# A change to a kernel

A Trainium2 kernel in raw Bass. Each change is traced through the code before it is run; then its result is given, and at the end why.

## The inputs

From the reference program:

~~~python
D_MODEL = 1024
BATCH = 1
SEQ = 256
DEPTH = 2
N_A = DEPTH // 2
N_B = DEPTH - N_A
CONV_W = 3
HEAD_DIM = 64
N_HEADS = D_MODEL // HEAD_DIM
N_KV_HEADS = 4
GROUP = N_HEADS // N_KV_HEADS
WINDOW = 128
BLOCK = 128
ROT_DIM = HEAD_DIM // 4
ROPE_THETA = 500000.0
D_FF = ((8 * D_MODEL // 3 + 255) // 256) * 256
EPS = 1e-6
NEG = -1e30
DEPTH_2 = 1
MLA_HEADS = 8
Q_LORA_RANK = 256
KV_LORA_RANK = 128
QK_NOPE_DIM = 64
QK_ROPE_DIM = 32
V_HEAD_DIM = 64
MLA_SCALE = (QK_NOPE_DIM + QK_ROPE_DIM) ** -0.5
Q_BLOCK = 128
RET_HEADS = 8
RET_HEAD_DIM = 64
RET_CHUNK = 128
D_MIX = MLA_HEADS * V_HEAD_DIM + RET_HEADS * RET_HEAD_DIM
D_FF_2 = 2816
ROPE_THETA_2 = 10000.0
IN_SIZES = (Q_LORA_RANK, KV_LORA_RANK, QK_ROPE_DIM,
            RET_HEADS * RET_HEAD_DIM, RET_HEADS * RET_HEAD_DIM,
            RET_HEADS * RET_HEAD_DIM, RET_HEADS * RET_HEAD_DIM)
D_IN = sum(IN_SIZES)
SPLIT_POINTS = tuple(int(s) for s in np.cumsum(IN_SIZES)[:-1])
_drawn_inputs = setup_inputs
def setup_inputs(seed=0):
    out = dict(first_inputs(seed))
    for name, value in second_inputs(seed + 1).items():
        if name != "x":
            out[name + "_2"] = value
    return out
def setup_inputs(seed=0):
    import zlib
    import numpy as np
    out = dict(_drawn_inputs(seed))
    spreads = {}
    factors = {'b_sinks': 4.022,
     'ffn1_norm_2': 8.0,
     'mix_norm_2': 7.213,
     'q_norm_2': 8.0,
     'kv_norm_2': 8.0,
     'ffn2_norm_2': 23.341}
    for name, (base, spread) in spreads.items():
        noise = np.random.default_rng([zlib.crc32(name.encode()), seed]).standard_normal(out[name].shape)
        drawn = base * np.exp(spread * noise) if base else spread * noise
        out[name] = __import__('jax').numpy.asarray(drawn.astype(out[name].dtype))
    for name, factor in factors.items():
        out[name] = (out[name] * factor).astype(out[name].dtype)
    return out
~~~

## The kernel

This version passes the check below. Parts that the changes do not touch are left out, as marked.

~~~python
import math
from contextlib import ExitStack
import numpy as np
import concourse.bass as bass
from concourse import mybir
F32 = mybir.dt.float32
F32R = mybir.dt.float32r
BF16 = mybir.dt.bfloat16
I32 = mybir.dt.int32
ALU = mybir.AluOpType
ACT = mybir.ActivationFunctionType
AX = mybir.AxisListType
P = 128
D = 1024
KT = D // P
SEQ = 256
EPS = 1e-6
NEG = -1e30
HEADS, KV_HEADS, HD = 16, 4, 64
PAIRS = HEADS // 2
ROT_HALF = 8
MLA_HEADS, NOPE, PE_DIM, QK = 8, 64, 32, 96
Q_RANK, KV_RANK = 256, 128
LATENT = Q_RANK + KV_RANK + PE_DIM
RET_HEADS, RHALF = 8, 32
MLA_SCALE = QK ** -0.5
# ... lines 27 to 54 left out
B_INDEX, C_INDEX, LAST = 2, 5, 7
# ... lines 56 to 58 left out
CONV = 67
# ... lines 60 to 104 left out
    for half in range(2):
# ... lines 106 to 426 left out
    for kt in range(3, 6):
# ... lines 428 to 435 left out
    for kt in range(6, 8):
# ... lines 437 to 460 left out
    for kt in range(5, 8):
        output(1, kt)
    step("tail", 1, B_INDEX)
def walk_latent(step, freed):
# ... lines 465 to 478 left out
    step("squares", 1, C_INDEX)
    refill(step, freed, 2)
    projects(0, 0)
    step("gain", 1, C_INDEX, 0)
    step("rest", 1, C_INDEX, 0)
    step("gain", 1, C_INDEX, 1)
    step("rest", 1, C_INDEX, 1)
# ... lines 486 to 559 left out
    for hd in range(3, 6):
        step("decay", hd)
# ... lines 562 to 611 left out
    for kt in range(4, 8):
        output(0, kt)
    step("tail", 0, C_INDEX)
    walk_join(step, 0, C_INDEX)
    for kt in range(4, 6):
        output(1, kt)
    refill(step, freed, 1)
    walk_prep(step, 0, C_INDEX + 1)
    for kt in range(6, 8):
        output(1, kt)
    step("tail", 1, C_INDEX)
    walk_join(step, 1, C_INDEX)
# ... lines 624 to 642 left out
def build(nc, x_in, opening_in, stream, consts_in, table_in, pos_in, posts_in, out):
    with ExitStack() as ctx:
        def sem(name):
            return ctx.enter_context(nc.semaphore(name))
        def rows2(name):
            return [sem(f"{name}{t}") for t in range(2)]
        at = [(nc.sbuf_base + 63) // 64 * 64]
        def place(name, shape, dt, offset=None):
            size = int(np.prod(shape[1:])) * (2 if dt == BF16 else 4)
            if offset is None:
                offset = at[0]
                at[0] += (size + 63) // 64 * 64
            assert offset + size <= nc.sbuf_usable_end, (name, offset + size)
            return nc.alloc_sbuf_tensor_at(name, shape, dt, offset=offset)
        raw = place("raw", [P, RAW * CHUNK], F32)
        w_high_at = at[0]
        w_high = place("w_high", [P, RING * CHUNK], F32R)
        w_low = place("w_low", [P, RING * CHUNK], F32R)
        xTh = [place(f"xTh{t}", [P, KT, P], F32R) for t in range(2)]
        xt_at = at[0]
        xTl = [place(f"xTl{t}", [P, KT, P], F32R) for t in range(2)]
# ... lines 664 to 669 stand in the diff
        stat = place("stat", [P, 64], F32)
        pos_i = place("pos_i", [P, 2], I32)
        trig = place("trig", [P, 8, 64], F32)
        decay_t = place("decay_t", [P, 8, 16], F32)
        mx = [place(f"mx{t}", [P, 16], F32) for t in range(2)]
        negm = [place(f"negm{t}", [P, 16], F32) for t in range(2)]
        lsum = [place(f"lsum{t}", [P, 16], F32) for t in range(2)]
        lrec = [place(f"lrec{t}", [P, 16], F32) for t in range(2)]
        gn = [place(f"gn{i}", [P, 4, 8], F32) for i in range(2)]
        nsink = place("nsink", [P, 16], F32)
        at[0] += (w_high_at - at[0]) % 512
        actT_at = at[0]
        aTh = [place(f"aTh{t}", [P, 2, P], F32R) for t in range(2)]
        aTl = [place(f"aTl{t}", [P, 2, P], F32R) for t in range(2)]
        latTh = place("latTh", [P, 3, P], F32R, actT_at)
        latTl = place("latTl", [P, 3, P], F32R, actT_at + 3 * P * 4)
        union = at[0]
# ... lines 687 to 691 left out
        cv = [place(f"cv{i}", [P, SEQ + 2], F32) for i in range(3)]
        yT = [place(f"yT{t}", [P, P], F32) for t in range(2)]
        first_w = place("first_w", [P, FIRST * CHUNK], F32)
        warm = place("warm", [P, 512], BF16)
        early = place("early", [P, EARLY * CHUNK], F32)
        at[0] = union
        qT = [place(f"qT{t}", [P, PAIRS, P], F32) for t in range(2)]
        qkv = [place(f"qkv{t}", [P, 1536], F32) for t in range(2)]
        kT = place("kT", [P, 2, SEQ], F32)
        x2h = [place(f"x2h{t}", [P, KT, P], F32R) for t in range(2)]
        x2l = [place(f"x2l{t}", [P, KT, P], F32R) for t in range(2)]
        sm = [place(f"sm{i}", [P, 4 * P + 4], F32) for i in range(2)]
        pr = [place(f"pr{i}", [P, 4 * P + 4], F32) for i in range(2)]
        prT = [place(f"prT{i}", [P, 4 * P], F32) for i in range(2)]
        xF = [place(f"xF{t}", [P, D], F32, union + 38 * 1024 + 4 * D * t) for t in range(2)]
        end_aTh = place("end_aTh", [P, 2, P], F32R, union + 34 * 1024)
# ... lines 708 to 719 stand in the diff
        mq_at = at[0]
# ... lines 721 to 727 stand in the diff
        rqk = [rqk_both[:, t, :] for t in range(2)]
        rv = [place(f"rv{t}", [P, 512], F32) for t in range(2)]
        p_at = at[0]
        mp = [place(f"mp{i}", [P, 2, SEQ], F32) for i in range(2)]
        latf = place("latf", [P, 3, P], F32, p_at)
        mpT_at = at[0]
        mpT = [place(f"mpT{i}", [P, 4 * P], F32) for i in range(2)]
        sd = [place(f"sd{i}", [P, 2, 2, SEQ], F32, p_at + i * 4096) for i in range(2)]
        yo = [place(f"yo{t}", [P, 512], F32, p_at + 2048 * t) for t in range(2)]
        ttmp = [place(f"ttmp{i}", [P, 2, 8, 16], F32, (p_at + 2048, p_at + 3072, mpT_at + 2048, mpT_at + 3072)[i]) for i in range(4)]
        late_ttmp = [place(f"late_ttmp{i}", [P, 2, 8, 16], F32, lat_at + 1024 * i) for i in range(4)]
        dm_at = [mq_at + 1536 * i for i in range(4)] + [mkT_at + 1536 * i for i in range(4)]
        dm = [place(f"dm{i}", [P, 3 * P], F32, dm_at[i]) for i in range(8)]
        dtmp = [place(f"dtmp{i}", [P, P], F32) for i in range(2)]
# ... lines 742 to 744 left out
        mask = consts[:, C_MASK:C_MASK + SEQ]
# ... lines 746 to 757 left out
        lrr = [stat[:, 20 + 2 * t:22 + 2 * t] for t in range(2)]
# ... lines 759 to 765 left out
        pD = [ctx.enter_context(nc.psum_tensor(f"pD{t}", [P, D], F32)) for t in range(2)]
        pG = [ctx.enter_context(nc.psum_tensor(f"pG{t}", [P, 512], F32)) for t in range(2)]
        pT = [ctx.enter_context(nc.psum_tensor(f"pT{t}", [P, 512], F32)) for t in range(2)]
# ... lines 769 to 776 left out
        h_loaded = rows2("h_loaded")
# ... lines 778 to 783 left out
        h_ready, ss_ready, r_ready = (rows2(n) for n in ("h_ready", "ss_ready", "r_ready"))
        pss_ready, pr_ready = (rows2(n) for n in ("pss_ready", "pr_ready"))
        hT_psum, hg_ready, xh_ready, xT_left, xT_right = (rows2(n) for n in ("hT_psum", "hg_ready", "xh_ready", "xT_left", "xT_right"))
        g_done0, d_done0 = sem("g_done0"), sem("d_done0")
        d_half = rows2("d_half")
        gate_ready, act_ready, actT_psum = (rows2(n) for n in ("gate_ready", "act_ready", "actT_psum"))
        cuT_ready, conv_done, ah_ready, aT_ready = (rows2(n) for n in ("cuT_ready", "conv_done", "ah_ready", "aT_ready"))
        halo_and_logs = sem("halo_and_logs")
        aB_ready, aF_moved = rows2("aB_ready"), rows2("aF_moved")
        hB_ready, hF_moved, hF_sent = sem("hB_ready"), rows2("hF_moved"), rows2("hF_sent")
        proj_done0 = sem("proj_done0")
        qkv_ready, rope_done, qkT_psum = rows2("qkv_ready"), sem("rope_done"), rows2("qkT_psum")
        kqT_act, kqT_dve = sem("kqT_act"), rows2("kqT_dve")
        s_done, sm_ready, p_ready, pn_ready = sem("s_done"), sem("sm_ready"), sem("p_ready"), sem("pn_ready")
        sink_set = sem("sink_set")
        pT_psum, pT_ready, pv_done = sem("pT_psum"), sem("pT_ready"), sem("pv_done")
# ... lines 800 to 807 stand in the diff
        rrope_done = rows2("rrope_done")
        rB_ready, rT_moved, rT_sent = sem("rB_ready"), sem("rT_moved"), sem("rT_sent")
        dm_exp, dm_ready = sem("dm_exp"), sem("dm_ready")
        rs_psum, sd_ready, rpv_done = sem("rs_psum"), sem("sd_ready"), sem("rpv_done")
        rgate, silu_ready = sem("rgate"), sem("silu_ready")
        gn_var, gn_r, gs_ready = sem("gn_var"), sem("gn_r"), sem("gs_ready")
        sq_ready, var_psum, ros_ready, yo_ready = sem("sq_ready"), sem("var_psum"), sem("ros_ready"), sem("yo_ready")
        catT_psum, cath_ready, catT_ready = sem("catT_psum"), rows2("cath_ready"), rows2("catT_ready")
        angles_ready, sincos_ready = sem("angles_ready"), sem("sincos_ready")
        pool_chain, ve_chain = sem("pool_chain"), sem("ve_chain")
        e_ready = sem("e_ready")
        def slot(c):
            return c % RING * CHUNK
        def split_count(c, shift=0):
# ... lines 822 to 828 left out
        def x_number(p, second=0):
            return p + second + (1 if p > B_INDEX else 0)
        def x_made(eng, t, number, halves=(0, 1)):
            for half in halves:
                eng.wait_ge((xT_left, xT_right)[half][t], number + 1)
# ... lines 834 to 839 left out
        def turned_h(t, p, half):
            if t == 1 and p == FFN3.index:
                return pD[1][:, 512 * half:512 * half + 512]
            return (pG, pT)[half][t][:]
        def act_parts(ph, t, b):
            return (end_aTh, end_aTl) if t and turned_in_product(ph, t, b) else (aTh[t], aTl[t])
        def gate_bank(ph, t, b):
            if beside(ph, t, b):
                return pG[1][:]
            return pD[t][:, 512:D] if ph.mixer and b == 0 else pG[t][:]
# ... lines 850 to 853 left out
        def turned_act(ph, t, b):
            if turned_by_pe(ph, t, b):
                return pT[t][:, 0:256].rearrange("p (k a r) -> p k a r", k=2, a=4)
# ... lines 857 to 874 left out
        def turned_bank(n, p):
            return pT[p][:] if n == SETS - 1 else pD[(0, 1, 0, 1, 1)[n]][:, 512 * p:512 * p + 512]
        def pv_bank(t, a):
            return pG[t][:] if a else pD[t][:, 0:512]
        def unit(x, n, p, extra):
            count, keys = heads_of(n)[3:]
            wide = P * keys + 1
            return x[p][:, 0:count * wide].rearrange("p (x k) -> p x k", x=count)[:, :, 0:wide - 1 + extra]
# ... lines 883 to 896 left out
        def x_bank(i, t):
            return pG[0][:] if (i, t) == (1, 0) else pD[t][:, 0:512]
# ... lines 899 to 975 left out
        def _(pool):
# ... lines 977 to 1032 left out
            def second_low(t, half, ph):
                if t and half:
                    low_right(t, x2h, x2l, x_number(B_INDEX, 1))
# ... lines 1036 to 1041 left out
            def parts(t, p, ph):
                low_right(t, xTh, xTl, x_number(p))
# ... lines 1044 to 1047 left out
            def rest(t, p, half, ph):
                if half:
                    low_right(t, xTh, xTl, x_number(p))
# ... lines 1051 to 1073 left out
            def rope(t, part, ph):
# ... lines 1075 to 1078 left out
                qk = qkv[t][:, (1024 if part else 256):(1536 if part else 1024)].rearrange("p (a f) -> p a f", f=HD)
                a, b = qk[:, :, 0:ROT_HALF], qk[:, :, ROT_HALF:2 * ROT_HALF]
                co, si = (rope1[:, t, i, :].unsqueeze(1).broadcast_to([P, n, ROT_HALF]) for i in range(2))
                tmp = [x[:, 0:n, :] for x in rtmp]
                pool.wait_ge(rope_done, 2 * (2 * part + t))
                pool.tensor_tensor(tmp[0], a, co, ALU.mult)
                pool.tensor_tensor(tmp[1], b, si, ALU.mult)
                pool.tensor_tensor(tmp[2], b, co, ALU.mult)
                link(pool.tensor_tensor(tmp[3], a, si, ALU.mult))
                pool.tensor_tensor(a, tmp[0], tmp[1], ALU.subtract).then_inc(rope_done, 1)
                pool.tensor_tensor(b, tmp[2], tmp[3], ALU.add).then_inc(rope_done, 1)
            def S(n, ph):
                for p in range(2):
                    if n == 0:
                        pool.wait_ge(tables_loaded, 48)
                    else:
                        pool.wait_ge(p_ready, exps_until(n - 1, p))
                    _, _, _, count, keys = heads_of(n)
                    pool.tensor_copy(unit(sm, n, p, 1)[:, :, P * keys:P * keys + 1],
# ... lines 1098 to 1109 stand in the diff
                pool.wait_ge(dm_exp, 3 * (hd + 1))
                pool.tensor_tensor(dm[hd][:, P:2 * P], dm[hd][:, P:2 * P], dtmp[hd % 2][:], ALU.mult).then_inc(dm_ready, 1)
            def GNvar(part, ph):
                g = gn[part]
                pool.wait_ge(gn_var, part + 1)
                pool.tensor_tensor(g[:, 3, :], g[:, 2, :], half_neg, ALU.pow).then_inc(gn_r, 1)
            def finish(ph):
                def weighted(t, cols):
                    return pool.tensor_tensor(hg[t][:, cols], h[t][:, cols], post[:, cols], ALU.mult)
                pool.wait_ge(post_loaded, 16 * (POST_NORMS + 1))
                for half in range(2):
                    pool.wait_ge(h_ready[0], 2 * FFN4.index + half + 1)
                    weighted(0, slice(512 * half, 512 * half + 512)).then_inc(end_weights, 1)
                pool.wait_ge(end_m, 1)
# ... lines 1124 to 1142 left out
        def _(sc):
            def split_high(c, static, shift):
# ... lines 1145 to 1151 left out
                sc.activation(w_high[:, slot(static):slot(static) + CHUNK], raw_of(static), ACT.Copy).then_inc(w_high_done, 1)
# ... lines 1153 to 1165 left out
            def square(t, p, half):
# ... lines 1167 to 1171 left out
                sc.activation(junk[t][:, cols], h[t][:, cols], ACT.Square, scale=D ** -0.5,
                              accum_out=ss[t][:, half:half + 1]).then_inc(ss_ready[t], 1)
            def high_part(t, high, n, half):
                sc.wait_ge(hg_ready[t], n + half + 1)
                sc.activation(high[t][:, 4 * half:4 * half + 4, :].rearrange("p k r -> p (k r)"),
                              hg[t][:, 512 * half:512 * half + 512], ACT.Copy).then_inc(xh_ready[t], 1)
# ... lines 1178 to 1186 left out
            def parts(t, p, ph):
                high_parts(t, xTh, 2 * x_number(p))
# ... lines 1189 to 1193 left out
            def gain(t, p, half, ph):
                high_part(t, xTh, 2 * x_number(p), half)
            def second(t, half, ph):
                high_part(t, x2h, 2 * x_number(B_INDEX, 1), half)
            def scaled(t, cols):
                return sc.activation(hg[t][:, cols], hg[t][:, cols], ACT.Copy, scale=rr[t])
            def finish(ph):
# ... lines 1201 to 1205 left out
                sc.activation(junk[1][:, third], h[1][:, third], ACT.Square, scale=D ** -0.5,
                              accum_out=ss[1][:, 1:2]).then_inc(ss_ready[1], 1)
                sc.wait_ge(h_ready[1], 2 * (LAST - 1) + 3)
                sc.activation(junk[1][:, fourth], h[1][:, fourth], ACT.Square, scale=D ** -0.5,
# ... lines 1210 to 1217 left out
            def weigh(t, k, half, ph):
                if k < POST_NORMS:
                    branch_done(sc, t, k, half)
                    cols = slice(512 * half, 512 * half + 512)
                    sc.activation(junk[t][:, cols], pD[t][:, cols], ACT.Square, scale=D ** -0.5,
# ... lines 1223 to 1227 left out
            def G(t, b, shift, ph):
# ... lines 1229 to 1237 left out
                sc.activation(gate[t][:], gate_bank(ph, t, b)[:, 0:256], ACT.Copy if ph.mixer else ACT.Silu,
                              scale=rr[t]).then_inc(gate_ready[t], 1)
            def T(t, b, shift, ph):
                if ph.mixer:
# ... lines 1242 to 1246 left out
                    sc.activation(cv[b % 3][:, 2 + P * t:2 + P * (t + 1)], pT[t][:, P:2 * P], ACT.Copy).then_inc(cuT_ready[t], 1)
# ... lines 1248 to 1251 left out
                    sc.activation(yT[t][:], cv[b % 3][:, P * t:P * t + P], ACT.Copy,
                                  scale=feats[:, CONV + 3 * b:CONV + 3 * b + 1]).then_inc(cuT_ready[t], 1)
                else:
# ... lines 1255 to 1260 left out
                    sc.activation(act_parts(ph, t, b)[0][:].rearrange("p k (a r) -> p k a r", a=4), turned_act(ph, t, b), ACT.Copy).then_inc(ah_ready[t], 1)
# ... lines 1262 to 1265 left out
            def Y(t, b, shift, ph):
                sc.wait_ge(conv_done[t], 3 * (b + 1))
                sc.activation(aTh[t][:, 0, :], yT[t][:], ACT.Copy).then_inc(ah_ready[t], 1)
            def proj(j, t, c, ph):
                if c == 3:
# ... lines 1271 to 1273 left out
                    src = pG[t][:] if j == 2 else pD[t][:, 512 * j:512 * j + 512]
                    sc.activation(qkv[t][:, 512 * j:512 * j + 512], src, ACT.Copy, scale=rr[t]).then_inc(qkv_ready[t], 1)
            def QKT(t, part, ph):
                if part == 0:
                    sc.wait_ge(qkT_psum[t], 1)
                    sc.activation(kT[:, :, P * t:P * (t + 1)], pD[t][:, 0:256].rearrange("p (a r) -> p a r", a=2),
                                  ACT.Copy).then_inc(kqT_act, 1)
            def E(n, ph):
# ... lines 1282 to 1292 left out
                if n == 0:
                    sc.wait_ge(angles_ready, 2)
                    sc.activation(lg_e, lg_ax, ACT.Exp, scale=-1.0).then_inc(e_ready, 1)
            def PT(n, p, ph):
# ... lines 1297 to 1299 left out
                sc.activation(prT[p][:], turned_bank(n, p), ACT.Copy).then_inc(pT_ready, 1)
            def AT(t, a, ph):
                sc.wait_ge(pv_done, 3 * a + (3 if t else 1))
                sc.activation(xTh[t][:, 4 * a:4 * a + 4, :].rearrange("p k r -> p (k r)"),
                              pv_bank(t, a), ACT.Copy).then_inc(aoh_ready[t], 1)
# ... lines 1305 to 1307 left out
            def copied(i, t):
                x_product(sc, i, t)
                if i == 0:
                    sc.wait_ge(r_ready[t], C_INDEX + 1)
                dst = [lat[t][:], rqk[t][:, 0:512], rqk[t][:, 512:1024], rv[t][:]][i]
                sc.activation(dst, x_bank(i, t)[:, 0:LATENT if i == 0 else 512], ACT.Copy, scale=rr[t]).then_inc(x_out[t], 1)
            def LAT(t, ph):
# ... lines 1315 to 1319 left out
                if t == 1:
                    sc.wait_ge(proj_done0, 7)
                sc.activation(latTh[:], latf[:], ACT.Copy).then_inc(lath_ready, 1)
            def U(t, ph):
                if t == 1:
                    sc.wait_ge(w_freed, C_U + 2)
                    sc.wait_ge(mT_psum, 2)
                else:
                    sc.wait_ge(proj_done0, 7)
                sc.wait_ge(lr_ready, t + 1)
                for half in range(2):
                    sc.activation(mq[:, 4 * half:4 * half + 4, :], (pG, pT)[half][0][:, 0:384].rearrange("p (a f) -> p a f", a=4),
                                  ACT.Copy, scale=lrr[t][:, 0:1]).then_inc(u_out, 1)
                if t == 1:
# ... lines 1334 to 1346 stand in the diff
                if v == 1:
                    sc.wait_ge(rrope_done[1], 1)
                sc.wait_ge(mmax_ready, v + 1)
                if v >= 2:
                    sc.wait_ge(mpT_psum, v - 1)
                for x in range(2):
                    hd = 2 * j + x
                    sc.activation(mp[v % 2][:, x, :], pG[v % 2][:, SEQ * x:SEQ * (x + 1)], ACT.Exp, bias=negm[t][:, hd:hd + 1],
                                  scale=MLA_SCALE, accum_out=lsum[t][:, hd:hd + 1]).then_inc(mp_ready, 1)
            def MPT(v, ph):
                sc.wait_ge(mpT_psum, v + 1)
                if v >= 2:
                    sc.wait_ge(mpv_done, v - 1)
                sc.activation(mpT[v % 2][:], pT[v % 2][:], ACT.Copy).then_inc(mpT_ready, 1)
            def decay(hd, ph):
                f, b = lg[:, hd:hd + 1], lg[:, 8 + hd:9 + hd]
                if hd == 0:
                    sc.wait_ge(halo_and_logs, 4)
                    sc.wait_ge(mT_psum, 4)
                if hd == 4:
                    sc.wait_ge(ms_psum, 8)
                if hd >= 2:
                    sc.wait_ge(dm_ready, hd - 1)
                sc.activation(dm[hd][:, P:3 * P], rel[:, 0:2 * P], ACT.Exp, scale=f).then_inc(dm_exp, 1)
                sc.activation(dtmp[hd % 2][:], rel[:, 2 * P:3 * P], ACT.Exp, scale=b).then_inc(dm_exp, 1)
                sc.activation(dm[hd][:, 0:P], rel[:, 3 * P:4 * P], ACT.Exp, scale=b).then_inc(dm_exp, 1)
            def gate_r(t, ph):
                x_product(sc, 4, t)
                sc.wait_ge(rB_ready, 2 * t + 2)
                sc.activation(rqk[t][:, 512:1024], pD[t][:, 0:512], ACT.Copy, scale=rr[t]).then_inc(rgate, 1)
# ... lines 1377 to 1380 left out
            def MAT(t, ph):
                x_product(sc, 4, t)
                sc.wait_ge(mpv_done, 4 * (t + 1))
                sc.activation(xTh[t][:, 0:4, :].rearrange("p k r -> p (k r)"), pD[t][:, 512:1024], ACT.Copy).then_inc(cath_ready[t], 1)
            def SQ(part, ph):
# ... lines 1386 to 1388 left out
                sc.activation(sq[part][:], pT[part][:], ACT.Square).then_inc(sq_ready, 1)
                sc.activation(roS[:, 2 * part:2 * part + 2, :].rearrange("p i r -> p (i r)"), pT[part][:], ACT.Copy).then_inc(ros_ready, 1)
            def RY(t, ph):
                sc.wait_ge(yo_ready, t + 1)
                sc.activation(xTh[t][:, 4:8, :].rearrange("p k r -> p (k r)"), yo[t][:], ACT.Copy).then_inc(cath_ready[t], 1)
# ... lines 1394 to 1397 left out
        def _(ve):
# ... lines 1399 to 1424 left out
            def gained_stage(t, a, b):
                cols = slice(P * a, P * b)
                src = xt[:, P * (2 * a + t * (b - a)):P * (2 * a + (t + 1) * (b - a))]
                g = feats[:, a:b].unsqueeze(2).broadcast_to([P, b - a, P])
                return ve.tensor_tensor(hg[t][:, cols].rearrange("p (k r) -> p k r", k=b - a), src.rearrange("p (k r) -> p k r", k=b - a),
                                        g, ALU.mult)
            def gained(t, col, half, src):
                g = feats[:, col + 4 * half:col + 4 * half + 4].unsqueeze(2).broadcast_to([P, 4, P])
                ve.tensor_tensor(hg[t][:, 512 * half:512 * half + 512].rearrange("p (k r) -> p k r", k=4),
                                 src.rearrange("p (k r) -> p k r", k=4), g, ALU.mult).then_inc(hg_ready[t], 1)
            def gained_spread(t, p, col, half):
# ... lines 1436 to 1438 left out
                g = feats[:, col + 4 * half:col + 4 * half + 4].unsqueeze(2).unsqueeze(3).broadcast_to([P, 4, 4, 32])
# ... lines 1440 to 1462 left out
            def parts(t, p, ph):
                low_left(t, xTh, xTl, x_number(p))
# ... lines 1465 to 1474 left out
            def rest(t, p, half, ph):
                if half == 0:
                    low_left(t, xTh, xTl, x_number(p))
            def second(t, half, ph):
                x_made(ve, t, x_number(B_INDEX), (half,))
                gained_half(t, B_INDEX, GAIN["q"], half)
            def second_low(t, half, ph):
                if half == 0:
                    low_left(t, x2h, x2l, x_number(B_INDEX, 1))
                elif t == 0:
                    ve.wait_ge(xh_ready[0], 2 * x_number(B_INDEX, 1) + 2)
# ... lines 1486 to 1488 left out
            def finish(ph):
# ... lines 1490 to 1494 left out
                for half, cols in enumerate((left, right)):
                    branch_done(ve, 0, k, half)
                    added(0, cols, pD[0][:, cols]).then_inc(h_ready[0], 1)
# ... lines 1498 to 1500 left out
                added(1, left, pD[1][:, left]).then_inc(h_ready[1], 1)
                ve.wait_ge(d_quarter, 1)
                added(1, right, pD[1][:, right]).then_inc(h_ready[1], 1)
                branch_done(ve, 1, k, 1)
                ve.wait_ge(h_ready[1], 2 * k + 2)
                added(1, fourth, pT[0][:, 0:256]).then_inc(h_ready[1], 1)
# ... lines 1507 to 1517 left out
            def tail(t, k, ph):
                if k < POST_NORMS:
                    ve.wait_ge(post_loaded, 16 * (k + 1))
                    for half in range(2):
                        cols = slice(512 * half, 512 * half + 512)
                        ve.wait_ge(pss_ready[t], 2 * k + half + 1)
                        chain(ve.tensor_tensor(hg[t][:, cols], pD[t][:, cols], post[:, cols], ALU.mult))
            def join(t, k, half, ph):
# ... lines 1526 to 1532 left out
                branch, factor = (hg, prr[t]) if k < POST_NORMS else (pD, 1.0 if k == C_INDEX else 0.5)
# ... lines 1534 to 1550 left out
            def T(t, b, shift, ph):
                n = ph.first_block + b + 1 + shift * (RING // (ph.cg + ph.kd))
                if ph.mixer:
# ... lines 1554 to 1562 left out
                    ve.tensor_tensor(yT[t][:], pT[t][:, 0:P], yT[t][:], ALU.mult).then_inc(conv_done[t], 1)
# ... lines 1564 to 1571 left out
            def rope(t, part, ph):
# ... lines 1573 to 1575 left out
                qk = qkv[t][:, 256:1024].rearrange("p (a f) -> p a f", f=HD)
                a, b = qk[:, :, 0:ROT_HALF], qk[:, :, ROT_HALF:2 * ROT_HALF]
                co, si = (rope1[:, t, i, :].unsqueeze(1).broadcast_to([P, 12, ROT_HALF]) for i in range(2))
# ... lines 1579 to 1583 left out
            def QKT(t, part, ph):
                ve.wait_ge(qkT_psum[t], 2 + part)
                src = pG[t][:] if part else pD[t][:, 512:1024]
                ve.tensor_copy(qT[t][:, 4 * part:4 * part + 4, :].rearrange("p a r -> p (a r)"), src).then_inc(kqT_dve[t], 1)
            def S(n, ph):
                t, _, _, count, keys = heads_of(n)
                ve.wait_ge(s_done, n + 1)
                for p in range(2):
# ... lines 1592 to 1594 left out
                    for x in range(count):
                        chain(ve.tensor_tensor_reduce(unit(sm, n, p, 0)[:, x, :], pT[p][:, P * keys * x:P * keys * (x + 1)],
                                                      mask[:, P * (1 - t):SEQ], HD ** -0.5, NEG, ALU.add, ALU.max,
# ... lines 1598 to 1600 left out
            def N(n, ph):
                t, _, _, count, keys = heads_of(n)
                for p in range(2):
# ... lines 1604 to 1607 left out
                    ve.tensor_tensor(unit(pr, n, p, 0), unit(pr, n, p, 0),
                                     lrec[t][:, cols].unsqueeze(2).broadcast_to([P, count, P * keys]), ALU.mult).then_inc(pn_ready, 1)
# ... lines 1610 to 1614 left out
            def LAT(t, ph):
                ve.wait_ge(latT_psum, t + 1)
                g = feats[:, GAIN_LAT:GAIN_LAT + 3].unsqueeze(2).broadcast_to([P, 3, P])
                ve.tensor_tensor(latf[:], pD[t][:, 512:896].rearrange("p (k r) -> p k r", k=3), g, ALU.mult).then_inc(latf_ready, 1)
                ve.wait_ge(lath_ready, t + 1)
                ve.tensor_tensor(latTl[:], latf[:], latTh[:].bitcast(F32), ALU.subtract).then_inc(latT_ready, 1)
            def RROPE(t, part, ph):
# ... lines 1622 to 1625 left out
                co, si = (x[:, t, :].rearrange("p (u f) -> p u f", u=2).unsqueeze(2).broadcast_to([P, 2, 8, 16]) for x in (cos2, sin2))
# ... lines 1627 to 1630 left out
                else:
                    rotate(x1, x2, co, si, [x[:] for x in ttmp]).then_inc(rrope_done[t], 1)
# ... lines 1633 to 1640 left out
            def rotate(x1, x2, co, si, tmp):
                products(x1, x2, co, si, tmp)
                return sums(x1, x2, tmp)
# ... lines 1644 to 1649 left out
                joined()
                chain(ve.tensor_tensor(x1, tmp[0], tmp[1], ALU.subtract))
                return ve.tensor_tensor(x2, tmp[2], tmp[3], ALU.add)
            def turns(t):
                return [x[:, t, 0:32:2] for x in (cos2, sin2)]
            def u_tmp():
                return [mpT[0][:, i * 128:i * 128 + 128].rearrange("p (a f) -> p a f", a=8) for i in range(4)]
            def KPE(t, ph):
                half = PE_DIM // 2
                if t == 0:
                    ve.wait_ge(sincos_ready, 2)
                else:
                    ve.wait_ge(x_out[1], 1)
                    ve.wait_ge(mT_psum, 2)
# ... lines 1664 to 1679 stand in the diff
                ve.wait_ge(ms_psum, v + 1)
                chain(ve.tensor_reduce(mx[t][:, 2 * j:2 * j + 2], pG[v % 2][:].rearrange("p (x k) -> p x k", x=2), AX.X, ALU.max,
                                       negate=True))
                joined()
                ve.tensor_scalar(negm[t][:, 2 * j:2 * j + 2], mx[t][:, 2 * j:2 * j + 2], MLA_SCALE, None, ALU.mult).then_inc(mmax_ready, 1)
            def MN(v, ph):
                t, j = v // 4, v % 4
                ve.wait_ge(mp_ready, 2 * (v + 1))
                chain(ve.reciprocal(lrec[t][:, 2 * j:2 * j + 2], lsum[t][:, 2 * j:2 * j + 2]))
                joined()
                ve.tensor_tensor(mp[v % 2][:], mp[v % 2][:], lrec[t][:, 2 * j:2 * j + 2].unsqueeze(2).broadcast_to([P, 2, SEQ]),
                                 ALU.mult).then_inc(mn_ready, 1)
            def VC(t, ph):
                ve.wait_ge(x_out[t], 4)
                chain(ve.tensor_reduce(gn[t][:, 0, :], rv[t][:].rearrange("p (a f) -> p a f", f=HD), AX.X, ALU.add))
                joined()
                ve.tensor_scalar(gn[t][:, 0, :], gn[t][:, 0, :], 1.0 / HD, None, ALU.mult).then_inc(vm_ready, 1)
            def RM(i, ph):
# ... lines 1698 to 1705 left out
                for jt in range(2):
                    for x in range(2):
                        ve.scalar_tensor_tensor(sd[i % 2][:, x, jt, :], pG[x][:, SEQ * jt:SEQ * (jt + 1)], HD ** -0.5,
                                                dm[2 * i + x][:, P * (1 - jt):P * (3 - jt)], ALU.mult, ALU.mult).then_inc(sd_ready, 1)
            def GNvar(part, ph):
                ve.wait_ge(var_psum, part + 1)
                ve.tensor_scalar(gn[part][:, 2, :], pT[0][:, 8 * part:8 * part + 8], EPS, None, ALU.add).then_inc(gn_var, 1)
            def GNout(part, ph):
                gated = rqk_both[:, :, 512 + 256 * part:768 + 256 * part].rearrange("p t (a f) -> p t a f", f=HD)
                r = gn[part][:, 3, :].rearrange("p (t a) -> p t a", t=2).unsqueeze(3).broadcast_to([P, 2, 4, HD])
# ... lines 1716 to 1723 left out
            def MAT(t, ph):
                ve.wait_ge(cath_ready[t], 1)
                ve.tensor_tensor(xTl[t][:, 0:4, :].rearrange("p k r -> p (k r)"), pD[t][:, 512:1024],
# ... lines 1727 to 1736 left out
        def _(pe):
# ... lines 1738 to 1773 left out
            def start(ph):
                pe.wait_ge(warm_ready, 1)
                for _ in range(WARM_UPS):
                    pe.matmul(pD[1][:, 0:512], warm[:, 0:P], warm[:], start=True, stop=True)
# ... lines 1778 to 1800 left out
            def G(t, b, shift, ph):
# ... lines 1802 to 1810 left out
                if not ph.mixer:
                    for i in range(ph.cg):
                        low_ready = None
                        if b == 0 and i % 2 == 0:
                            low_ready = high_made(t, x_number(ph.index), i // 2)
# ... lines 1816 to 1826 left out
                for kt in range(KT):
                    low_ready = None
                    if b == (1 if ph.mixer else 0) and kt % 4 == 0:
                        low_ready = high_made(t, x_number(ph.index), kt // 4)
# ... lines 1831 to 1846 left out
            def turn_act(t, b, ph):
                pe.wait_ge(act_ready[t], ph.first_block + b + 1)
                turned(pT[t][:, 0:P], act[t][:, 0:P])
                turned(pT[t][:, P:2 * P], act[t][:, P:2 * P]).then_inc(actT_psum[t], 1)
            def turn_gated(t, b, ph):
                pe.wait_ge(act_ready[t], ph.first_block + b + 1)
                turned(pT[t][:, 0:P], gate[t][:, 0:P])
                turned(pT[t][:, P:2 * P], act[t][:, 0:P]).then_inc(actT_psum[t], 1)
# ... lines 1855 to 1860 left out
            def Dn(t, b, shift, ph):
# ... lines 1862 to 1866 left out
                if not last:
                    for k in range(ph.kd):
# ... lines 1869 to 1871 left out
                        mm = chunk_passes([(pD[t][:, 512 * half:512 * half + 512], high[:, k, :], low[:, k, :], slot(c) + 512 * half, 512,
# ... lines 1873 to 1880 left out
                for k, half in order[:2] if ends else order:
# ... lines 1882 to 1884 left out
                    mm = three_passes(pD[t][:, 512 * half:512 * half + 512], high[:, k, :], low[:, k, :],
# ... lines 1886 to 1891 left out
                for quarter in (2, 3) if ends else ():
                    dst = pT[0][:, 0:256] if quarter == 3 else pD[1][:, 512:768]
# ... lines 1894 to 1900 left out
            def proj(j, t, c, ph):
                dst = pG[t][:] if j == 2 else pD[t][:, 512 * j:512 * j + 512]
                high, low = (x2h, x2l) if j else (xTh, xTl)
                low_ready = None
                if j == 2 and c == 0:
                    x_made(pe, t, x_number(B_INDEX, 1))
                elif j < 2 and c % 2 == 0:
                    low_ready = high_made(t, x_number(B_INDEX, j), c // 2)
# ... lines 1909 to 1915 left out
            def QKT(t, part, ph):
                pe.wait_ge(rope_done, 2 * (2 * part + t + 1))
                if part == 0:
                    for i in range(2):
                        mm = turned(pD[t][:, P * i:P * (i + 1)], qkv[t][:, 256 + P * i:256 + P * (i + 1)])
                    mm.then_inc(qkT_psum[t], 1)
                for i in range(4):
                    first = 512 + 512 * part + P * i
                    mm = turned((pG[t][:] if part else pD[t][:, 512:1024])[:, i * P:(i + 1) * P], qkv[t][:, first:first + P])
                mm.then_inc(qkT_psum[t], 1)
            def S(n, ph):
                t, a, first, count, keys = heads_of(n)
                if n == 0:
                    x_made(pe, 1, x_number(B_INDEX, 1))
# ... lines 1930 to 1936 left out
                for x in range(count):
                    for p in range(2):
                        part = slice(HD * p, HD * p + HD)
                        mm = pe.matmul(pT[p][:, P * keys * x:P * keys * (x + 1)], qT[t][part, 4 * a + first + x, :],
# ... lines 1941 to 1954 left out
            def PV(n, ph):
                t, a, first, count, keys = heads_of(n)
                turned_copied(n)
                for kt in range(keys):
                    for p in range(2):
                        kv = 2 * a + p
                        mm = pe.matmul(pv_bank(t, a)[HD * p:HD * p + HD, P * first:P * (first + count)],
                                       qkv[kt][:, HD * kv:HD * kv + HD], prT[p][:, P * count * kt:P * count * (kt + 1)],
                                       start=kt == 0, stop=kt == keys - 1)
                mm.then_inc(pv_done, 1)
            def out_product(t, kt, w):
                pieces = [(pD[t][:, 512 * half:512 * half + 512], xTh[t][:, kt, :], xTl[t][:, kt, :], slot(w) + 512 * half, 512,
# ... lines 1967 to 1984 left out
            def X(i, t, c, ph):
                n = LATENT if i == 0 else 512
                low_ready = None
                if i == 0 and c % 2 == 0:
                    low_ready = high_made(t, x_number(C_INDEX), c // 2)
# ... lines 1990 to 1998 left out
            def LAT_(t, ph):
                pe.wait_ge(x_out[t], 1)
                for k in range(3):
                    mm = turned(pD[t][:, 512 + P * k:512 + P * (k + 1)], lat[t][:, P * k:P * (k + 1)])
                mm.then_inc(latT_psum, 1)
            def U(t, ph):
                pe.wait_ge(latT_ready, t + 1)
                if t == 1:
                    pe.wait_ge(mqT_ready, 2)
                    pe.wait_ge(mkT_ready, 2)
                else:
                    x_made(pe, 1, x_number(C_INDEX))
                for k in range(3):
                    w = C_U + k
                    if t == 0:
                        split_done(pe, w)
                    for half in range(2):
                        if k < 2:
                            mm = three_passes((pG, pT)[half][0][:, 0:384], latTh[:, k, :], latTl[:, k, :], slot(w) + 384 * half, 384,
                                              k == 0, k == 1)
                        else:
                            mm = three_passes((pG, pT)[half][1][:], latTh[:, k, :], latTl[:, k, :], slot(w) + 512 * half, 512, True, True)
                    if t == 1:
                        mm.then_inc(w_freed, 1)
# ... lines 2023 to 2029 stand in the diff
                    for hd in range(MLA_HEADS):
                        mm = turned((pG, pT)[hd // 4][i][0:QK, hd % 4 * P:(hd % 4 + 1) * P], src[:, hd, :])
                    mm.then_inc(mT_psum, 1)
# ... lines 2033 to 2038 stand in the diff
                if v >= 2:
                    pe.wait_ge(mp_ready, 2 * (v - 1))
                for x in range(2):
                    hd = 2 * j + x
                    mm = pe.matmul(pG[v % 2][:, SEQ * x:SEQ * (x + 1)], mqT[:, t, hd, :], mkT[:, hd, :],
                                   start=True, stop=True)
                mm.then_inc(ms_psum, 1)
            def MPT(v, ph):
                pe.wait_ge(mn_ready, v + 1)
                if v >= 2:
                    pe.wait_ge(mpT_ready, v - 1)
                for x in range(2):
                    for kt in range(2):
                        mm = turned(pT[v % 2][:, (2 * x + kt) * P:(2 * x + kt + 1) * P], mp[v % 2][:, x, P * kt:P * (kt + 1)])
# ... lines 2053 to 2064 stand in the diff
                    pe.wait_ge(mp_ready, 16)
                    pe.wait_ge(rT_moved, 128)
                    pe.wait_ge(rT_sent, 128)
                else:
                    pe.wait_ge(sd_ready, 4 * i)
                for jt in range(2):
                    for x in range(2):
                        part = slice(HD * x, HD * (x + 1))
                        mm = pe.matmul(pG[x][:, SEQ * jt:SEQ * (jt + 1)], rkT[part, jt, i, :, :].rearrange("p a j -> p (a j)"), rqT[part, :, :, i, :],
                                       start=True, stop=True)
                mm.then_inc(rs_psum, 1)
            def RPV(i, ph):
                if i == 0:
                    pe.wait_ge(mpT_ready, 8)
                    pe.wait_ge(vc_ready, 2)
                for jt in range(2):
                    pe.wait_ge(sd_ready, 4 * i + 2 * jt + 2)
                    for x in range(2):
                        hd = 2 * i + x
                        mm = pe.matmul(pT[i // 2][HD * x:HD * (x + 1), SEQ * (i % 2):SEQ * (i % 2 + 1)], rv[jt][:, HD * hd:HD * (hd + 1)],
                                       sd[i % 2][:, x, jt, :], start=jt == 0, stop=jt == 1)
                mm.then_inc(rpv_done, 1)
            def VAR(part, ph):
# ... lines 2088 to 2092 left out
                for i in range(2):
                    for t in range(2):
                        first = 8 * part + 4 * t + 2 * i
                        mm = pe.matmul(pT[0][:, first:first + 2], sq[part][:, SEQ * i + P * t:SEQ * i + P * (t + 1)], half_mean,
# ... lines 2097 to 2118 left out
    half, k, i, q = np.ix_(range(2), range(4), range(32), range(4))
    return (512 * half + 32 * (4 * q + k) + i).reshape(-1)
def turned_heads():
    u, m, x, f = np.ix_(range(4), range(4), range(2), range(16))
    return (HD * (2 * m + x) + 16 * u + f).reshape(-1)
def weight_chunks(w):
    parts = []
    def sliced(cols, pad=0, spread=False):
# ... lines 2127 to 2130 left out
        wide = cols.reshape(KT, P, -1).transpose(1, 0, 2).reshape(P, -1)
        return list(wide.reshape(P, -1, CHUNK).transpose(1, 0, 2))
    def blocks(ph, inputs, output):
        found = {}
        wide = ph.cols // len(inputs)
        for b in range(ph.nb):
            cols = np.concatenate([m[:, wide * b:wide * (b + 1)] for m in inputs], axis=1)
# ... lines 2138 to 2154 left out
    q = w["b_w_q"][0].reshape(D, HEADS, HD)[:, order, :].reshape(D, D)
    for j in range(2):
        parts.extend(sliced(q[:, 512 * j:512 * j + 512]))
    parts.extend(w["b_w_o"][0].reshape(HEADS, HD, D)[order].reshape(KT, P, D))
# ... lines 2159 to 2161 left out
    parts.extend(sliced(w_in[:, 0:LATENT], 512 - LATENT, C_INDEX in BOTH_SPREAD))
    uq, ukv = w["w_uq_2"][0], w["w_ukv_2"][0].reshape(KV_RANK, MLA_HEADS, 2, HD)
    pad = np.zeros((P, CHUNK - uq.shape[1]), uq.dtype)
    for i in range(4):
# ... lines 2166 to 2169 left out
        parts.extend(sliced(cols[:, turned_heads()] if i < 2 else cols, 0, C_INDEX in BOTH_SPREAD))
# ... lines 2171 to 2177 left out
def shape_constants(feats):
# ... lines 2179 to 2183 left out
    angle = (np.arange(SEQ, dtype=f32)[:, None] * inv[None, :]).astype(f32)
# ... lines 2185 to 2193 left out
    for x in range(2):
        c[HD * x:HD * (x + 1), C_HALF + x] = 1.0 / HD
    return c
def kernel(**inputs):
# ... lines 2198 to 2204 left out
    feats = np.ascontiguousarray(np.concatenate(
        [by_feature(g) for g in (w["a_pre_norm"][0], w["ffn_pre_norm"][0], w["kv_norm"], w["b_pre_norm"][0])]
        + [by_spread(w["ffn_pre_norm"][1], FFN2.index), by_spread(w["ffn1_norm_2"][0], FFN3.index), by_spread(w["mix_norm_2"][0], C_INDEX)]
# ... lines 2208 to 2212 left out
    arrays = {
# ... lines 2214 to 2217 left out
        "table": np.ascontiguousarray(np.broadcast_to(row, (P, TAB))),
# ... lines 2219 to 2224 left out
    out = nc.dram_tensor("out", (SEQ, D), F32, kind="ExternalOutput").ap()
    build(nc, *args, out)
    result = run_bass_kernel_spmd(nc, [{f"in_{k}": a for k, a in arrays.items()}], core_ids=[0])
    return result.results[0]["out"].reshape(1, SEQ, D)
~~~

## The check

Each version is built for the chip and then run in the instruction-level simulator with its race detector on. The run must end, and the outputs must be finite and agree with the reference within bounds. A version can fail by a data race, a semaphore race, a deadlock, NaN or inf, wrong values, a read of memory that it has not written, or a refusal by the build. The simulator fills memory that was never written with NaN and refuses most reads of bytes that still belong to an earlier tile.

## Change 1, to the kernel above

~~~diff
--- before.py
+++ after.py
@@ -664,6 +664,7 @@
         xt = place("xt", [P, 2 * D], F32, xt_at)
         h = [place(f"h{t}", [P, D], F32) for t in range(2)]
         post = place("post", [P, D], F32)
+        junk_at = at[0]
         junk = [place(f"junk{t}", [P, D], BF16) for t in range(2)]
         consts = place("consts", [P, CONSTS], F32)
         table = place("table", [P, TAB], F32)
@@ -708,12 +709,13 @@
         end_aTl = place("end_aTl", [P, 2, P], F32R, union + 35 * 1024)
         rtmp = [place(f"rtmp{i}", [P, 12, ROT_HALF], F32, actT_at + 384 * i) for i in range(4)]
         at[0] = union
-        mqT = place("mqT", [QK, 2, MLA_HEADS, P], F32)
+        mqT = place("mqT", [P, 2, MLA_HEADS, P], F32)
         rT = place("rT", [P, 2, 2, 512], F32, union)
         rqT = rT[:, :, 0, :].rearrange("p t (a m j) -> p t a m j", a=4, m=4)
         rkT = rT[:, :, 1, :].rearrange("p t (m a j) -> p t m a j", a=4, m=4)
         mkT_at = at[0]
-        mkT = place("mkT", [QK, MLA_HEADS, SEQ], F32)
+        mkT = place("mkT", [P, MLA_HEADS, SEQ], F32)
+        turned_pads = place("turned_pads", [P, 4, 1024], F32, union)
         lat_at = at[0]
         lat = [place(f"lat{t}", [P, LATENT], F32) for t in range(2)]
         at[0] = lat_at + 4 * P * 8
@@ -721,7 +723,8 @@
         mq = place("mq", [P, MLA_HEADS, QK], F32)
         mk = place("mk", [P, MLA_HEADS, QK], F32)
         mv_at = at[0]
-        mv = [place(f"mv{t}", [P, 512], F32) for t in range(2)]
+        mv = [place(f"mv{t}", [P, 4, 3, HD], F32, (mv_at, junk_at)[t]) for t in range(2)]
+        at[0] = mv_at + 2 * 2048
         sq = [place(f"sq{i}", [P, 512], F32, mv_at + 2048 * i) for i in range(2)]
         roS = place("roS", [P, 4, SEQ], F32, lat_at)
         rqk_both = place("rqk", [P, 2, 1024], F32)
@@ -800,8 +803,8 @@
         aoh_ready, aoT_ready = (rows2(n) for n in ("aoh_ready", "aoT_ready"))
         x_out, lat_ss, lr_ready = rows2("x_out"), sem("lat_ss"), sem("lr_ready")
         latT_psum, latf_ready, lath_ready, latT_ready = (sem(n) for n in ("latT_psum", "latf_ready", "lath_ready", "latT_ready"))
-        u_out, mqk_ready, mT_psum = sem("u_out"), rows2("mqk_ready"), sem("mT_psum")
-        mqT_ready, mkT_ready = sem("mqT_ready"), sem("mkT_ready")
+        u_out, mqk_ready, mT_psum = sem("u_out"), sem("mqk_ready"), sem("mT_psum")
+        mqT_ready, mkT_ready, pads_zero = sem("mqT_ready"), sem("mkT_ready"), sem("pads_zero")
         ms_psum, mmax_ready, mp_ready = sem("ms_psum"), sem("mmax_ready"), sem("mp_ready")
         mpT_psum, mpT_ready, mpv_done = sem("mpT_psum"), sem("mpT_ready"), sem("mpv_done")
         mn_ready, vm_ready, vc_ready = sem("mn_ready"), sem("vm_ready"), sem("vc_ready")
@@ -1098,12 +1101,22 @@
                                      table[:, T_SINK:T_SINK + 16][:, columns(n, p)].unsqueeze(2)).then_inc(sink_set, 1)
             def LAT(t, ph):
                 pool.wait_ge(lat_ss, 2 * t + 2)
+                if t == 1:
+                    pool.wait_ge(pads_zero, 5)
                 link(pool.tensor_scalar(lms[t][:, 0:1], lss[t][:, 0:1], 1.0 / Q_RANK, EPS, ALU.mult, ALU.add))
                 link(pool.tensor_scalar(lms[t][:, 1:2], lss[t][:, 1:2], 1.0 / KV_RANK, EPS, ALU.mult, ALU.add))
                 pool.tensor_tensor(lrr[t], lms[t], half_neg[:, 0:2], ALU.pow).then_inc(lr_ready, 1)
+                pool.memset(mv[t][:, :, 1, :], 0.0).then_inc(pads_zero, 1)
+                if t == 0:
+                    pool.wait_ge(lr_ready, 1)
+                    pool.wait_ge(pads_zero, 1)
+                    for r in range(2):
+                        x_made(pool, r, x_number(C_INDEX))
+                    for i in range(4):
+                        pool.memset(turned_pads[QK:P, i, :], 0.0).then_inc(pads_zero, 1)
             def VC(t, ph):
                 pool.wait_ge(vm_ready, t + 1)
-                pool.wait_ge(mn_ready, 4 * t + 3)
+                pool.wait_ge(mn_ready, 4 * t + (3 if t == 0 else 4))
                 z = rv[t][:].rearrange("p (a f) -> p a f", f=HD)
                 pool.tensor_tensor(z, z, gn[t][:, 0, :].unsqueeze(2).broadcast_to([P, RET_HEADS, HD]), ALU.subtract).then_inc(vc_ready, 1)
             def decay(hd, ph):
@@ -1334,13 +1347,13 @@
                     sc.wait_ge(w_freed, C_U + 3)
                 sc.activation(mk[:, :, 0:NOPE], pG[1][:].rearrange("p (a f) -> p a f", a=8), ACT.Copy,
                               scale=lrr[t][:, 1:2]).then_inc(u_out, 1)
-                sc.activation(mv[t][:], pT[1][:], ACT.Copy, scale=lrr[t][:, 1:2]).then_inc(u_out, 1)
+                sc.activation(mv[t][:, :, 0:3:2, :], pT[1][:].rearrange("p (j x f) -> p j x f", x=2, f=HD), ACT.Copy, scale=lrr[t][:, 1:2]).then_inc(u_out, 1)
                 if t == 1:
                     copied(2, 1)
             def MT(t, ph):
                 sc.wait_ge(mT_psum, 2 * t + 1)
                 for half in range(2):
-                    sc.activation(mqT[:, t, 4 * half:4 * half + 4, :],
+                    sc.activation(mqT[0:QK, t, 4 * half:4 * half + 4, :],
                                   (pG, pT)[half][0][0:QK, :].rearrange("p (a r) -> p a r", a=4), ACT.Copy).then_inc(mqT_ready, 1)
             def ME(v, ph):
                 t, j = v // 4, v % 4
@@ -1664,16 +1677,16 @@
                 kp = lat[t][:, Q_RANK + KV_RANK:LATENT]
                 chain(rotate(kp[:, 0:half], kp[:, half:PE_DIM], *turns(t), [x[:, 0, :] for x in u_tmp()]))
                 joined()
-                ve.tensor_copy(mk[:, :, NOPE:QK], kp.unsqueeze(1).broadcast_to([P, MLA_HEADS, PE_DIM])).then_inc(mqk_ready[t], 1)
+                ve.tensor_copy(mk[:, :, NOPE:QK], kp.unsqueeze(1).broadcast_to([P, MLA_HEADS, PE_DIM])).then_inc(mqk_ready, 1)
             def U(t, ph):
                 half = PE_DIM // 2
                 ve.wait_ge(u_out, 4 * t + 2)
                 wide = [x.unsqueeze(1).broadcast_to([P, 8, half]) for x in turns(t)]
-                rotate(mq[:, :, NOPE:NOPE + half], mq[:, :, NOPE + half:QK], *wide, u_tmp()).then_inc(mqk_ready[t], 1)
+                rotate(mq[:, :, NOPE:NOPE + half], mq[:, :, NOPE + half:QK], *wide, u_tmp()).then_inc(mqk_ready, 1)
             def MT(t, ph):
                 ve.wait_ge(mT_psum, 2 * t + 2)
                 for half in range(2):
-                    ve.tensor_copy(mkT[:, 4 * half:4 * half + 4, P * t:P * (t + 1)],
+                    ve.tensor_copy(mkT[0:QK, 4 * half:4 * half + 4, P * t:P * (t + 1)],
                                    (pG, pT)[half][1][0:QK, :].rearrange("p (a r) -> p a r", a=4)).then_inc(mkT_ready, 1)
             def MS(v, ph):
                 t, j = v // 4, v % 4
@@ -2023,7 +2036,7 @@
                 if t == 0:
                     mm.then_inc(proj_done0, 1)
             def MT(t, ph):
-                pe.wait_ge(mqk_ready[t], 2)
+                pe.wait_ge(mqk_ready, 2 * t + 2)
                 for i, src in enumerate((mq, mk)):
                     if i == 1:
                         pe.wait_ge(u_out, 4 * t + 4)
@@ -2033,6 +2046,7 @@
             def MS(v, ph):
                 t, j = v // 4, v % 4
                 if v == 0:
+                    pe.wait_ge(pads_zero, 5)
                     for r in range(2):
                         pe.wait_ge(mqT_ready, 2 * r + 2)
                         pe.wait_ge(mkT_ready, 2 * r + 2)
@@ -2053,12 +2067,14 @@
                 mm.then_inc(mpT_psum, 1)
             def MPV(v, ph):
                 t, j = v // 4, v % 4
+                if v == 0:
+                    pe.wait_ge(pads_zero, 6)
                 pe.wait_ge(mpT_ready, v + 1)
                 for kt in range(2):
                     for x in range(2):
-                        hd = 2 * j + x
-                        mm = pe.matmul(pD[t][HD * x:HD * (x + 1), 512 + P * j:512 + P * (j + 1)], mv[kt][:, HD * hd:HD * (hd + 1)],
-                                       mpT[v % 2][:, (2 * x + kt) * P:(2 * x + kt + 1) * P], start=kt == 0, stop=kt == 1)
+                        mm = pe.matmul(pD[t][:, 512 + P * j:512 + P * (j + 1)], mv[kt][:, j, x:x + 2, :].rearrange("p c f -> p (c f)"),
+                                       mpT[v % 2][:, (2 * x + kt) * P:(2 * x + kt + 1) * P],
+                                       start=kt == 0 and x == 0, stop=kt == 1 and x == 1)
                 mm.then_inc(mpv_done, 1)
             def RS(i, ph):
                 if i == 0:
~~~

### Trace

1. The diff in order.
 a. `junk_at` records the offset of `junk`.
 b. `mqT` and `mkT` grow from 96 to 128 partitions; `turned_pads` [P,4,1024] is laid at `union`.
 c. `mv[t]` becomes [P,4,3,64], with `mv[1]` at `junk_at`; `at[0]` is set to `mv_at + 4096`.
 d. `mqk_ready` becomes one semaphore; `pads_zero` is added.
 e. Pool `LAT` gains memsets of `mv` column 1 and of pad partitions 96 to 127, with waits; Pool `VC(1)` waits for `mn_ready` 8 in place of 7.
 f. ACT `U` writes columns 0 and 2 of `mv`; `MT` on ACT and Vector writes partitions 0:96.
 g. Vector `KPE` and `U` increment the single `mqk_ready`; PE `MT` waits for 2t+2.
 h. PE `MS(0)` waits for `pads_zero` 5, and `MPV(0)` for 6; `MPV` uses 128-column stationary operands and one accumulation group per pair.

2. Placement. `mqT` takes 2·8·128·4 = 8192 bytes per partition, and `mkT` takes 8·256·4 = 8192. Neither depends on the partition count, so `lat_at` does not move. `turned_pads` takes 4·4096 = 16384 bytes from `union`, exactly both tensors. `mv[0]` takes 4·3·64·4 = 3072 bytes inside the 4096 reserved. `mv[1]` takes 3072 inside the two `junk` tiles, 2·1024·2 = 4096 bytes. The offset after `mv` is the old one, so there is no space question.

3. Do the pads meet every contracted row? `MS` now contracts partitions 0 to 127 of `mqT[:, t, hd, :]` and `mkT[:, hd, :]`. Partitions 0:96 come from the two `MT` copies, waited for by `mqT_ready` and `mkT_ready`. Partitions 96:128 come from `pool.memset(turned_pads[QK:P, i, :], 0.0)` for i = 0..3, 4096 bytes each: i = 0,1 cover `mqT`, i = 2,3 cover `mkT`. The pad products are 0·0, so the scores are unchanged. The memset starts at partition 96, a quadrant start, and is in SBUF, which GpSimd may write.

4. Counts of `pads_zero`. Pool `LAT(0)`: the `mv[0]` memset makes 1, then `pool.wait_ge(pads_zero, 1)`, then four memsets make 5. Pool `LAT(1)` waits for 5 before its `mv[1]` memset makes 6. PE waits for 5 at `MS(0)` and 6 at `MPV(0)`. The value 5 needs all four pad memsets, as the sixth increment stands behind a wait for 5. All increments are Pool's, and 6 covers both `mv` tiles. No count can be met by a wrong increment.

5. Can the pad memsets overtake older users of the `union` bytes? `qT` lies at 0 to 8192, `qkv[0]` at 8192 to 14336, `qkv[1]` at 14336 to 20480, so the pads cover phase B data. Pool waits `x_made(pool, r, x_number(C_INDEX))` for both row tiles. Those operands derive from `h` after the earlier phases' products, so the phase B reads by PE lie behind them. This closes on that chain.

6. Does that wait deadlock? `xT_right` is raised by Pool itself, in `rest` with half 1. `walk_latent` prints `step("rest", 1, C_INDEX, 1)` near its start, after `projects(0, 0)`. If a Pool `LAT(0)` preceded it, Pool would wait on its own later work. The lines that place `LAT` are left out. PE `U(0)` already waits `x_made(pe, 1, x_number(C_INDEX))`, and the name `projects` suggests X products only, so nothing printed puts `LAT` first. The `lr_ready` increment is issued before the new wait, so ACT `U(0)` is not held by it.

7. `mv[0]` bytes. They start 4096 + 6144 bytes after `lat_at`, at `union` + 26624, where `x2h[1]` lay in phase B. The memset stands behind `lat_ss` ≥ 2, which counts `LAT` work on `lat[0]`, itself behind `x_out[0]` and C-phase PE products. That is after phase B. `sq[0]` and `sq[1]` later overlay this tile; they follow the RPV products. The Trainium skill's tensor page says matmuls start and complete in program order, so MPV reads issued earlier on PE are finished by then.

8. `mv[1]` over `junk`. ACT writes `junk` for squares; the C_INDEX squares precede `LAT`. If the left-out `LAT` lines also write `junk`, the Pool memset waits for `lat_ss` 4, which is after both. The value columns are written by ACT in `U(1)`, behind `sc.wait_ge(lr_ready, t + 1)`, and Pool `LAT(1)` raises `lr_ready` only after its `lat_ss` wait. Pool writes column 1 and ACT columns 0 and 2, which are disjoint. The next shown junk writers are squares of C_INDEX+1, after the join that needs `MAT` and the output products, hence after MPV. `weigh` acts only for k < POST_NORMS, and `join` treats C_INDEX apart with `pD` as its branch. No printed writer falls inside the lifetime.

9. MPV by hand. For j = 0: x = 0 takes columns 0,1 of `mv`, [V0 | 0]; x = 1 takes columns 1,2, [0 | V1]. Output is pD[t] partitions 0:128, columns 512 to 639. The first product kt=0,x=0 has start; the other three accumulate; the stop is on kt=1,x=1. Rows 0:64 get V0·P0 summed over kt plus zero, rows 64:128 get V1·P1. ACT fills `0:3:2` from `(j x f)`, so column 0 is head 2j and column 2 is head 2j+1, the old order. For j = 3 the columns are 896 to 1023, still in the bank. By the skill's PSUM page a start clears only written bits over the bank, not data, and the earlier j groups are already complete. The operand is [128,128], contiguous within a row.

10. Single `mqk_ready`. Could `KPE(1)` supply the second of t=0's counts? `KPE(1)` has `ve.wait_ge(mT_psum, 2)`, and PE `MT(0)` raises that only after waiting for `mqk_ready` 2. So 2 means KPE(0) and U(0), and 4 adds KPE(1) and U(1). All four increments are on Vector. Ordered.

11. `VC(1)` at `mn_ready` 8. `MN(7)` needs `ME(7)`. ACT `decay(hd)` with hd ≥ 2 needs Pool `decay`, so a cycle would need such an ACT decay before `ME(7)` and Pool's matching decay behind `VC(1)`. The interleaving is left out; the printed run of decays 3 to 5 stands late in the walk, and from hd 4 they need `ms_psum` 8 anyway. No cycle is shown. RPV's `vc_ready` wait comes after MPT products.

12. Weighing. Zero padding, counts, shapes and sums close. The riskiest access is `mv[1]` in the junk bytes, closed by `pool.wait_ge(lat_ss, 2 * t + 2)` and ACT `U`'s wait for `lr_ready`. The residual doubt is a deadlock from hidden step order (steps 6 and 11). The forecast is a pass.

Verdict before the run: it passes the check (chance of passing: 82 in 100).

### Result

The version read memory that it had not written, or went out of bounds.

~~~text
RuntimeError: Attempt to read data for sbuf tensor mqT_126 (id: 83) accessed memory that's potentially conflicting with
  - turned_pads_129 (line 656, 
~~~

## Trying a fix

The read is of `mqT_126` (id 83). `turned_pads_129` is the tensor it conflicts with, and line 656 is the `nc.alloc_sbuf_tensor_at` in `place`; the message is cut there. `MS` now reads `mqT[:, t, hd, :]` on 128 partitions. `MT` wrote 0:96 under the name `mqT`, but Pool `LAT(0)` wrote 96:128 as `turned_pads`, an own tensor of 4·4096 = 16384 bytes from `union`. Those zeros belong to `turned_pads`, so the read through `mqT` is refused. `mkT`, the upper 8192 bytes, has the same slip. The change's `turned_pads` line set it off. A repair has to write the pads under the names that `MS` reads: two memsets of `mqT` and two of `mkT`, which keeps `pads_zero` at 5. Dropping the alias leaves no second owner.

~~~diff
--- before.py
+++ after.py
@@ -716,5 +716,4 @@
         mkT_at = at[0]
         mkT = place("mkT", [P, MLA_HEADS, SEQ], F32)
-        turned_pads = place("turned_pads", [P, 4, 1024], F32, union)
         lat_at = at[0]
         lat = [place(f"lat{t}", [P, LATENT], F32) for t in range(2)]
@@ -1113,6 +1112,7 @@
                     for r in range(2):
                         x_made(pool, r, x_number(C_INDEX))
-                    for i in range(4):
-                        pool.memset(turned_pads[QK:P, i, :], 0.0).then_inc(pads_zero, 1)
+                    for i in range(2):
+                        pool.memset(mqT[QK:P, i, :, :], 0.0).then_inc(pads_zero, 1)
+                        pool.memset(mkT[QK:P, 4 * i:4 * i + 4, :], 0.0).then_inc(pads_zero, 1)
             def VC(t, ph):
                 pool.wait_ge(vm_ready, t + 1)
~~~

Each memset still clears 1024 words per partition from partition 96, and four increments follow the first, so the waits for 5 and 6 hold. `turned_pads` had a given offset, so removing it moves nothing. `mqT` and `mkT` then own every row that `MS` contracts. `mv` is already written and read under one name. What remains is a fault the refusal hid, such as an order between `rT` or `mv[1]` and left-out steps. A pass is more likely. Chance of passing: 80 in 100.

The patched version passed the check.

The run confirms that the refusal is gone; the patched version was not run on a chip. The patch only quiets the check: the same bytes get the same zeros behind the same waits, and nothing of the change is given up. The `mkT` memsets were not tested alone. "leaves no second owner" holds for the bytes as `MS` reads them, but not for the placement: `rT = place("rT", [P, 2, 2, 512], F32, union)` still overlays `mqT`, and `dm[4]` to `dm[7]` overlay `mkT`.

## Why change 1 failed

The stated check gives the rule: most reads are refused where their bytes still belong to an earlier tile, whatever value they hold. Before the change `mqT` and `mkT` had `QK` partitions, the two `MT` copies wrote all of them under those names, and `MS` read no others.

Only the checker objects to this fault: the addresses, dtype and zeros are the same, and `pe.wait_ge(pads_zero, 5)` holds PE until all four memsets complete, which the GPSIMD page of the Trainium skill says means the data has landed. By that page a chip would read zeros; not run there.

The trace in hindsight. Step 3 went wrong. It closed on "The pad products are 0·0, so the scores are unchanged", following addresses and never the name under which the bytes were written. Step 2 had already found `turned_pads` to be "exactly both tensors" and treated that only as a question of space.

Step 5 follows only the `h` chain and names only the phase B reads by PE, and step 7's "after phase B" rests on C-phase PE products alone. The patched version zeroes the same bytes behind the same waits and passes. Step 12 called `mv[1]` in the junk bytes the riskiest access; that tile is read and written under one name. The deadlock doubts of steps 6 and 11 concern lines that the patch leaves alone, and the patched version ends.

To carry over. When a change initialises part of a tensor through a second overlapping `place` name and then reads it under the first, check that every byte read was last written through the tensor that reads it (a view of that tensor counts as the same), even if addresses, values and waits agree.
